# Decoder layer: gated convolution, windowed attention, convolutional feed-forward, layer norms

A Trainium2 kernel in raw Bass, and a series of changes to it. Each change is traced through the code, then its result is given.

The kernel walks five chunks of tokens, and `plan()` fixes one common order of matmul groups and side stages that every engine's program follows. SP loads weight panels into `w_raw`, ACT rounds them into `w_hi`, Pool subtracts to get `w_lo`, and PE multiplies high and low parts in three matmuls per block into PSUM banks 0 to 4. Bank 5 serves the convolution, and banks 6 and 7 serve attention and the layer norms, whose mean and variance come from matmuls with `mean8` or `mean4`. DVE and ACT take the sums out, normalise in place and keep scratch in `sq`, which attention's `prob`, `prob_t` and `v_tok` overlay. All order across engines comes from counting semaphores that the producing instruction raises.

## The inputs

The reference program's inputs, by name, type and shape:

~~~text
x_prompt: float32 [1, 2048, 1024]
x_sample: float32 [1, 32, 1024]
p_prompt: float32 [1, 1, 2048, 256]
p_sample: float32 [1, 1, 32, 256]
cache_attn_k: float32 [1, 1, 128, 2, 64]
cache_attn_v: float32 [1, 1, 128, 2, 64]
state_conv: float32 [1, 1, 30, 512]
state_ffn_conv: float32 [1, 1, 2, 5632]
w_in: float32 [1, 1024, 1792]
attn_sinks: float32 [1, 8]
conv_dw_w: float32 [1, 31, 512]
conv_dw_b: float32 [1, 512]
conv_ln_g: float32 [1, 512]
conv_ln_b: float32 [1, 512]
w_out: float32 [1, 1024, 1024]
ln1_g: float32 [1, 1024]
ln1_b: float32 [1, 1024]
w_up: float32 [1, 1024, 5632]
ffn_dw_w: float32 [1, 3, 5632]
ffn_dw_b: float32 [1, 5632]
w_down: float32 [1, 2816, 1024]
ln2_g: float32 [1, 1024]
ln2_b: float32 [1, 1024]
w_pe: float32 [1, 256, 1024]
w_pg: float32 [1, 1024, 1024]
b_pg: float32 [1, 1024]
~~~

## The kernel

This version passes the check below. Parts that the changes do not touch are left out, as marked.

~~~python
import numpy as np
import concourse.bass as bass
from concourse import mybir
F32 = mybir.dt.float32
F32R = mybir.dt.float32r
ALU = mybir.AluOpType
ACT = mybir.ActivationFunctionType
AX = mybir.AxisListType
P = 128
D_MODEL, SEQ, DEC, PAST = 1024, 2048, 32, 4096
CHUNK, HD, N_HEADS, N_KV, WINDOW = 64, 64, 8, 2, 128
ROT, THETA = HD // 4, 500000.0
ATTN_W, KV_W, CONV_W = N_HEADS * HD, N_KV * HD, D_MODEL // 2
CONV_K, FFN_K, D_FF, PLE = 31, 3, 2816, 256
EPS, ALPHA, SCALE = 1e-5, 2.0 ** 0.25, HD ** -0.5
TOKENS = SEQ + DEC
KB = D_MODEL // P
HB = ATTN_W // P
FB = D_FF // P
PB = PLE // P
HALO, FHALO = CONV_K - 1, FFN_K - 1
NEG = -1e30
LENS = [384, 448, 448, 448, 320]
NT = len(LENS)
LAST = NT - 1
STARTS = [sum(LENS[:t]) for t in range(NT)]
GAP = LENS[LAST]
SMP = GAP + FHALO
WIDTH = LENS[:LAST] + [SMP + DEC]
WM = max(WIDTH)
COLS = SEQ + FHALO + DEC
K_CACHE = CHUNK + GAP
K_SMP = K_CACHE + CHUNK
K_COLS = max(CHUNK + WM, K_SMP + DEC)
G_STATE = HALO + GAP
G_SMP = G_STATE + HALO
G_END = G_SMP + DEC
G_COLS = HALO + WM
UNITS = [-(-n // P) for n in LENS[:LAST]] + [-(-LENS[LAST] // P) + 1]
# ... lines 40 to 44 left out
PARAM_COLS = _at
GLU = list(range(2 * HB))
KVQ = list(range(2 * HB, 2 * HB + 2 + HB))
IN_K, IN_V, IN_Q = 2 * HB, 2 * HB + 1, 2 * HB + 2
LATE = [IN_K] + list(range(IN_Q, IN_Q + HB))
N_IN = IN_Q + HB
PARTS = [list(range(0, 8)), list(range(8, 16)), list(range(16, FB))]
PANEL = {"in": 0, "out": N_IN, "pg": N_IN + KB, "u": N_IN + 2 * KB, "d": N_IN + 2 * KB + 2 * FB,
         "pe": N_IN + 2 * KB + 2 * FB + 3 * KB}
PANELS = PANEL["pe"] + KB
MAIN = ("in", "out", "u", "d", "pg", "pe")
MB, WS, RS, FS, XS = 5, 4, 3, 9, 2
CONV_BANK, AUX = 5, 6
X1_LOW_BEHIND, ATT_LOW_BEHIND = (6, 10), 2 * N_IN - 1 - len(LATE) + WS - 1
RUNNING = (("ln1", 0), ("ln1", LAST))
SPREAD = (("ln2", LAST - 1),)
def plan():
    out = []
    def stage(*what):
        out.append(what)
# ... lines 65 to 99 left out
    def beside(steps):
        for what in steps:
            if type(what) is int:
                first_taps(what)
            else:
                stage(*what)
# ... lines 106 to 130 left out
    for i in range(NT):
# ... lines 132 to 143 left out
            two = {11: ("tree",), 13: ("mean", "centre"), 14: ("square",), 16: ("sqtree",), 18: ("var", "root"),
                   19: ("scale",), 21: ("affine",)}
            if i == LAST - 1:
                two = {12: ("tree",), 15: ("mean", "centre"), 16: ("square",), 17: ("sqtree",), 20: ("var", "root", "scale"),
                       21: ("affine",)}
        elif i:
            one = {0: ("mean", "centre", "square"), 1: ("sqtree",), 2: ("var", "root", "scale"), 3: ("affine",), 5: ("lo",)}
            two = {7: ("tree",)}
        else:
            one = {0: ("mean", "centre", "square"), 2: ("var", "root", "scale"), 4: ("affine", "high"), 5: ("lo",)}
            two = {}
        if i == 0:
            one = {0: ("sqtree", 0), 1: ("var", "root", "scale", "affine", 1), 2: (2, "lo"), 3: (3,), 4: (4,)}
# ... lines 157 to 164 left out
                stage(name, "ln1", i)
            for name in two.get(n, ()):
                stage(name, "ln2", i - 1)
            if 1 <= i < LAST and n in (3, 5):
                stage("x_split" if n == 3 else "x_low", i + 1)
        late = {0: [("mean",), ("centre",)], 1: [("square",)], 2: [("sqtree",)], 4: [("var",), ("root",), ("scale", 0, 1)],
                5: [("scale", 2, 3), ("affine", 0)], 6: [("affine", 1, 2)], 7: [("affine", 3)]}
        slots = [[("u", i, 2 * j), ("u", i, 2 * j + 1)] for j in range(9)]
        slots += [[("d", i, 0, 2 * k), ("d", i, 0, 2 * k + 1)] for k in range(4)]
        slots += [[("u", i, 2 * j), ("u", i, 2 * j + 1)] for j in range(9, 17)]
        slots += [[("d", i, 1, 2 * k), ("d", i, 1, 2 * k + 1)] for k in range(4)]
        slots += [[("u", i, 2 * j), ("u", i, 2 * j + 1)] for j in range(17, FB)]
        slots += [[("pg", i, m), ("pe", i, m)] for m in range(KB)]
# ... lines 178 to 212 left out
PLAN = plan()
ORDER = [e for e in PLAN if e[0] in MAIN]
NUM = {e: n for n, e in enumerate(ORDER)}
PIECED = (("cln", 0), ("ln2", LAST))
HALVES = 4
LN_NO = {e[1:]: n for n, e in enumerate([e for e in PLAN if e[0] == "tree"])}
LAST_NO = LN_NO["ln2", LAST]
LAST_ACT = 5
PIECES = [slice(k, k + 2) for k in range(0, KB, 2)]
GROUPS = len(ORDER)
assert len(NUM) == GROUPS == NT * PANELS
def cast_behind(n):
    return min(n + (WS - 1 if n < 6 else WS if n < 8 else WS + 1), GROUPS)
SUM_NO = {e: n for n, e in enumerate([e for e in LN_NO if e not in PIECED])}
assert LN_NO["cln", 0] == 0
def signals(n):
    return sum(HB if e == ("cln", 0) else len(pieces(*e)) for e in list(LN_NO)[:n])
def ready_before(t):
    return sum(len(pieces("ln1", i)) for i in range(t))
def pieces(name, t):
    return PIECES if (name, t) in RUNNING + SPREAD else [slice(0, HB if name == "cln" else KB)]
END = signals(LAST_NO)
def panel_of(e):
    return PANEL[e[0]] + (e[2] * KB + e[3] if e[0] == "d" else e[2])
def blocks_in(e):
    return len(PARTS[e[2]]) if e[0] == "d" else PB if e[0] == "pe" else KB
def f_slot(t, j):
    return (t * (FB + PB) + j) % FS
def unit_no(t, u):
    return sum(UNITS[:t]) + u
class Chain:
    def __init__(self, eng, sem):
        self.eng, self.sem, self.n = eng, sem, 0
    def step(self, ins):
        ins.then_inc(self.sem, 1)
        self.n += 1
    def wait(self):
        self.eng.wait_ge(self.sem, self.n)
def build(nc, I, O):
    sem = nc.alloc_semaphore
    at = [-(-nc.sbuf_base // 32) * 32]
    def place(name, cols, dt=F32, offset=None):
        size = int(np.prod(cols)) * 4
        if offset is None:
            offset = at[0]
            at[0] += -(-size // 32) * 32
        return nc.alloc_sbuf_tensor_at(name, [P, *cols], dt, offset=offset)
# ... lines 260 to 285 left out
    turned = place("turned", [2, WM], offset=u_base)
    xres = place("xres", [XS, WM])
    cos = place("cos", [WM])
    sin = place("sin", [WM])
    sq_base = at[0]
    sq = place("sq", [KB, WM])
    prob = place("prob", [N_HEADS, P], offset=sq_base)
    prob_t = place("prob_t", [N_HEADS, P], offset=sq_base + N_HEADS * P * 4)
    v_tok = place("v_tok", [8, P], offset=sq_base + 2 * N_HEADS * P * 4)
    small_base = sq_base + (2 * N_HEADS + 8) * P * 4
    smx, smax, snm, ssk, ssum, sesk, sden, sinv = (
        place(name, [N_HEADS], offset=small_base + 32 * n)
        for n, name in enumerate(("smx", "smax", "snm", "ssk", "ssum", "sesk", "sden", "sinv")))
    assert (2 * N_HEADS + 8) * P + 8 * N_HEADS <= KB * WM
    par = place("par", [PARAM_COLS])
    u_state = place("u_state", [2 * FB, FHALO])
    u_last = place("u_last", [2, 2 * FB, FHALO])
    ident = place("ident", [P])
    mean8 = place("mean8", [P])
    mean4 = place("mean4", [P])
    u_prev = place("u_prev", [2, 2 * FB, FHALO])
    zero = place("zero", [HB, FHALO])
    eps = place("eps", [1])
    spare = place("spare", [1])
    assert at[0] <= nc.sbuf_usable_end, (at[0], nc.sbuf_usable_end)
    ps = nc.alloc_psum_tensor("ps", [P, 8, 512], F32)
    def prm(name, k=0):
        return par[:, PARAMS[name] + k:PARAMS[name] + k + 1]
    pe_main = sem("pe_main")
    raw_in = [sem(f"raw_in{k}") for k in range(RS)]
    w_hi_done, w_lo_done = sem("w_hi_done"), sem("w_lo_done")
    first_hi, first_lo = sem("first_hi"), sem("first_lo")
    const_in, const_set, zero_set, state_in, cache_in = (
        sem(n) for n in ("const_in", "const_set", "zero_set", "state_in", "cache_in"))
    x_in = [sem("x_in0"), sem("x_in1")]
    x1_in = [sem("x1_in0"), sem("x1_in1")]
    x_hi, x_lo, x1_lo, att0_lo = sem("x_hi"), sem("x_lo"), sem("x1_lo"), sem("att0_lo")
    table_in = sem("table_in")
    xres_in = [sem(f"xres_in{k}") for k in range(XS)]
    p_in, p_hi, p_lo = sem("p_in"), sem("p_hi"), sem("p_lo")
    gate_done, glu_done, qk_done, v_done = (sem(n) for n in ("gate_done", "glu_done", "qk_done", "v_done"))
    conv_in, conv_read, conv_done, halo_done = sem("conv_in"), sem("conv_read"), sem("conv_done"), sem("halo_done")
    z_done, down_done, sig_done, ple_done, ple_added = (
        sem(n) for n in ("z_done", "down_done", "sig_done", "ple_done", "ple_added"))
    tap0_done, taps_done, silu_done, prod_done, f_hi_done, f_lo_done, kept_done = (
        sem(n) for n in ("tap0_done", "taps_done", "silu_done", "prod_done", "f_hi_done", "f_lo_done", "kept_done"))
    sum_done, mean_done, centred, sq_done, sqsum_done, var_done, std_done, scaled, affine_done = (
        sem(n) for n in ("sum_done", "mean_done", "centred", "sq_done", "sqsum_done", "var_done", "std_done", "scaled",
                         "affine_done"))
    hi_done, h_ready, mix_lo, att_hi, att_lo = (
        sem(n) for n in ("hi_done", "h_ready", "mix_lo", "att_hi", "att_lo"))
    vt_done, vtok_done, mask_set, s_done, neg_max, exp_done, prob_done, turn_done, probt_done, o_done, att_done = (
        sem(n) for n in ("vt_done", "vtok_done", "mask_set", "s_done", "neg_max", "exp_done", "prob_done", "turn_done",
                         "probt_done", "o_done", "att_done"))
    end_act, end_dve = sem("end_act"), sem("end_dve")
    last_summed, last_paired = sem("last_summed"), sem("last_paired")
    cln_weighted, cln_sigmoid_done = sem("cln_weighted"), sem("cln_sigmoid_done")
    dve_step, act_step = sem("dve_step"), sem("act_step")
    y_out, rows_out, cache_out = sem("y_out"), sem("rows_out"), sem("cache_out")
    CONSTS = 3
    low = [e[1:] for e in PLAN if e[0] == "lo"]
    hi_no = {e: sum(HB if f == ("cln", 0) else len(pieces(*f)) for f in low[:n]) for n, e in enumerate(low)}
    def bank(e):
        return NUM[e] % MB
    def computed(eng, e):
        eng.wait_ge(pe_main, NUM[e] + 1)
    def last_in(t):
        return max((e for e in ORDER if e[0:2] == ("in", t)), key=NUM.get)
# ... lines 354 to 374 left out
    def prompt_and_sample(t, prompt_at, sample_at):
        return [(0, prompt_at, LENS[t])] + ([(SMP, sample_at, DEC)] if t == LAST else [])
    def windows(t):
        return [(CHUNK * c, P) for c in range(LENS[t] // CHUNK)] + ([(K_CACHE, CHUNK + DEC)] if t == LAST else [])
    def unit(t, u):
        smp = t == LAST and u == UNITS[t] - 1
        return (DEC, CHUNK + DEC, True) if smp else (min(P, LENS[t] - u * P), P, False)
    def ln_of(name, t):
        w = WIDTH[t]
        if name == "cln":
            return a_raw[1][:, :, 0:w], a_hi[:, HB:KB, 0:w], a_lo[1][:, :, 0:w], HB, w
        if name == "ln1":
            return h_raw[:, :, 0:w], h_hi[:, :, 0:w], h_lo[:, :, 0:w], KB, w
        return res[:, :, 0:w], None, None, KB, w
    with nc.Block() as block:
        @block.sync
        def _(sp):
            def load_behind(n):
                if n == RS - 1:
                    for name, dst in (("par", par[:]), ("ident", ident[:]), ("u_state", u_state[:])):
                        sp.dma_start(dst, I[name]).then_inc(const_in, 16)
                if n == RS:
                    sp.dma_start(cos[:, 0:WIDTH[0]], I["cos"][:, 0:WIDTH[0]]).then_inc(table_in, 16)
                    sp.dma_start(sin[:, 0:WIDTH[0]], I["sin"][:, 0:WIDTH[0]]).then_inc(table_in, 16)
                for half, after in ((0, 6), (1, 8)):
                    if n == after:
                        b = slice(HB * half, HB * half + HB)
                        sp.dma_start(x1_raw[:, b, 0:WIDTH[1]],
                                     I["xT"].rearrange("(b p) t -> p b t", p=P)[:, b, STARTS[1]:STARTS[1] + WIDTH[1]]
                                     ).then_inc(x1_in[half], 16)
                if n == N_IN:
                    for m in range(XS):
                        sp.dma_start(xres[:, m, 0:WIDTH[0]], I["xT"][m * P:m * P + P, 0:WIDTH[0]]).then_inc(xres_in[m], 16)
                if n == 2 * N_IN:
                    sp.dma_start(O["ks"][:, 0:WINDOW - DEC], I["kc"][:, DEC:]).then_inc(cache_out, 16)
                    sp.dma_start(O["vs"][:, 0:WINDOW - DEC], I["vc"][:, DEC:]).then_inc(cache_out, 16)
            for n, e in enumerate(ORDER):
                if n >= RS:
                    sp.wait_ge(w_lo_done, n - RS + 1)
                if n == 1:
                    sp.wait_ge(x_in[0], 16)
                w = blocks_in(e) * P
                sp.dma_start(w_raw[:, n % RS, 0:w], I["panels"][panel_of(e), :, 0:w]).then_inc(raw_in[n % RS], 16)
                load_behind(n)
            last = LAST % 2
            sp.wait_ge(qk_done, NT * (1 + HB))
            sp.wait_ge(v_done, NT)
            sp.dma_start(O["kp"], k_ext[:, last, K_CACHE - WINDOW:K_CACHE]).then_inc(rows_out, 16)
            sp.dma_start(O["vp"], v_ext[:, last, K_CACHE - WINDOW:K_CACHE]).then_inc(rows_out, 16)
            sp.dma_start(O["ks"][:, WINDOW - DEC:], k_ext[:, last, K_SMP:K_SMP + DEC]).then_inc(rows_out, 16)
            sp.dma_start(O["vs"][:, WINDOW - DEC:], v_ext[:, last, K_SMP:K_SMP + DEC]).then_inc(rows_out, 16)
            sp.wait_ge(glu_done, NT * HB)
            sp.wait_ge(state_in, 16)
            sp.dma_start(O["glast"][:, 0], g_in[:, :, G_STATE - HALO:G_STATE]).then_inc(rows_out, 16)
            sp.dma_start(O["glast"][:, 1], g_in[:, :, G_END - HALO:G_END]).then_inc(rows_out, 16)
            sp.wait_ge(kept_done, 2 * FB)
            sp.dma_start(O["ulast"], u_last[:]).then_inc(rows_out, 16)
            y = O["yT"].rearrange("(b p) t -> p b t", p=P)
            for half in range(2):
                b = slice(HB * half, HB * half + HB)
                sp.wait_ge(end_act, LAST_ACT if half else HB)
                if half:
                    sp.wait_ge(end_dve, KB - LAST_ACT)
                for tok, c, cnt in prompt_and_sample(LAST, STARTS[LAST], SEQ)[:1 if half else 2]:
                    sp.dma_start(y[:, b, c:c + cnt], res[:, b, tok:tok + cnt]).then_inc(y_out, 16)
            sp.wait_ge(rows_out, 7 * 16)
            sp.wait_ge(cache_out, 2 * 16)
            sp.wait_ge(y_out, 16 * (NT + 3))
        @block.gpsimd
        def _(pool):
            pool.memset(zero[:], 0.0).then_inc(zero_set, 1)
            pool.memset(k_ext[:, 0, 0:CHUNK], 0.0)
            pool.memset(v_ext[:, 0, 0:CHUNK], 0.0)
            pool.memset(g_in[:, :, 0:HALO], 0.0)
            pool.memset(mean8[:], 1.0 / D_MODEL)
            pool.memset(mean4[:], 1.0 / CONV_W)
            pool.memset(eps[:], EPS).then_inc(const_set, 1)
            for n, e in enumerate(ORDER):
                w = blocks_in(e) * P
                pool.wait_ge(w_hi_done if n else first_hi, n + 1)
                for half, c in enumerate((slice(0, w // 2), slice(w // 2, w))):
                    if n == 0 and half:
                        pool.wait_ge(w_hi_done, 1)
                    ins = pool.tensor_tensor(w_lo[:, n % WS, c], w_raw[:, n % RS, c], w_hi[:, n % WS, c].bitcast(F32),
                                             ALU.subtract)
                    if n == 0 and half == 0:
                        ins.then_inc(first_lo, 1)
                ins.then_inc(w_lo_done, 1)
                for half, panel in enumerate(X1_LOW_BEHIND):
                    if n == panel:
                        pool.wait_ge(x_hi, 3 + half)
                        for b in range(HB * half, HB * half + HB):
                            pool.tensor_tensor(f_lo[:, b, 0:WIDTH[1]], x1_raw[:, b, 0:WIDTH[1]],
                                               f_hi[:, b, 0:WIDTH[1]].bitcast(F32), ALU.subtract).then_inc(x1_lo, 1)
                if n == ATT_LOW_BEHIND:
                    pool.wait_ge(att_hi, 1)
                    for b in range(HB):
                        pool.tensor_tensor(a_lo[0][:, b, 0:WIDTH[0]], a_raw[0][:, b, 0:WIDTH[0]],
                                           a_hi[:, b, 0:WIDTH[0]].bitcast(F32), ALU.subtract).then_inc(att0_lo, 1)
        @block.tensor
        def _(pe):
            def ready(e):
# ... lines 477 to 486 left out
                elif kind == "u" and k == 0:
                    pe.wait_ge(h_ready, ready_before(t) + (1 if ("ln1", t) in RUNNING else len(pieces("ln1", t))))
                elif kind == "d" and e[3] == 0:
                    pe.wait_ge(f_lo_done, t * FB + PARTS[k][-1] + 1)
# ... lines 491 to 513 left out
            def multiply(n, k, x, out, first, last):
                sl, c, (hi, lo) = n % WS, slice(k * P, k * P + P), x
                pe.matmul(out, w_hi[:, sl, c], hi, start=first, stop=False)
                pe.matmul(out, w_hi[:, sl, c], lo, start=False, stop=False)
                return pe.matmul(out, w_lo[:, sl, c], hi, start=False, stop=last)
            def group(e):
                n = NUM[e]
                done = HB if e[0] == "out" and e[1] == 0 and e[2] < HALVES else 0
                pe.wait_ge(w_lo_done if n else first_lo, n + 1)
                ready(e)
                if n >= MB:
                    taken(pe, ORDER[n - MB])
                xs, w = operands(e)
                first = FHALO if e[0] == "u" else 0
                out = ps[:, n % MB, first:first + w]
                for k in range(done, len(xs)):
                    if n == 0 and k == HB:
                        pe.wait_ge(w_lo_done, 1)
                        pe.wait_ge(x_lo, 2)
                    if e == ("out", 0, 0):
                        pe.wait_ge(mix_lo, k - HB + 1)
                    if e[0] == "u" and e[2] == 0 and ("ln1", e[1]) in RUNNING and k % 2 == 0:
                        pe.wait_ge(h_ready, ready_before(e[1]) + k // 2 + 1)
                    mm = multiply(n, k, xs[k], out, k == 0, k == len(xs) - 1)
                mm.then_inc(pe_main, 1)
            def values_by_token(t):
                pe.wait_ge(v_done, t + 1)
                if t == LAST:
                    pe.wait_ge(cache_in, 32)
                if t == 0:
                    pe.wait_ge(const_in, 16 * CONSTS)
                    pe.wait_ge(const_set, 1)
                else:
                    before = LN_NO["ln2", t - 2] if t >= 2 else LN_NO["ln1", 0]
                    pe.wait_ge(scaled, signals(before + 1))
                for n, (c, keys) in enumerate(windows(t)):
                    mm = pe.transpose(ps[0:keys, AUX + n // 4, n % 4 * P:n % 4 * P + P], v_ext[:, t % 2, c:c + keys], ident[:])
                mm.then_inc(vt_done, 1)
            def scores(t, u):
                rows, keys, smp = unit(t, u)
# ... lines 554 to 561 left out
                for h in range(HB):
                    for kv in range(N_KV):
# ... lines 564 to 568 left out
                        for ab in range(rows // CHUNK):
                            none = CHUNK if first and ab == 0 else 0
                            c = u * P + ab * CHUNK
                            mm = pe.matmul(ps[CHUNK * ab:CHUNK * ab + CHUNK, AUX + kv, h * P + none:(h + 1) * P],
                                           q[r, h, c:c + CHUNK], k_ext[r, t % 2, c + none:c + P],
                                           start=True, stop=True)
                mm.then_inc(s_done, 1)
            def turn(t, u):
                rows, keys, smp = unit(t, u)
                pe.wait_ge(prob_done, unit_no(t, u) + 1)
                for h in range(N_HEADS):
                    mm = pe.transpose(ps[0:keys, AUX + h // HB, h % HB * P:h % HB * P + rows], prob[0:rows, h, 0:keys],
                                      ident[0:rows, 0:rows])
                mm.then_inc(turn_done, 1)
            def mixed(t, u):
                rows, keys, smp = unit(t, u)
# ... lines 585 to 587 left out
                for kv in range(N_KV):
                    for ab in range(rows // n):
                        mm = pe.matmul(ps[HD * kv:HD * kv + HD, AUX, ab * HB * CHUNK:ab * HB * CHUNK + HB * n],
                                       v_tok[0:keys, window + ab, HD * kv:HD * kv + HD],
                                       prob_t[0:keys, HB * kv:HB * kv + HB, CHUNK * ab:CHUNK * ab + n],
                                       start=True, stop=True)
                mm.then_inc(o_done, 1)
            def mean(name, t, done, arrived, b):
                ones = mean4 if name == "cln" else mean8
                pe.wait_ge(arrived, SUM_NO[name, t] + 1)
                pe.matmul(ps[:, b, 0:WIDTH[t]], ones[:], sq[:, 0, 0:WIDTH[t]], start=True, stop=True).then_inc(done, 1)
            def first_mean(lo, hi):
                w = WIDTH[0]
                if lo == 0:
                    pe.wait_ge(att_done, unit_no(0, UNITS[0]))
                pe.wait_ge(conv_done, hi)
                for c in range(lo, hi):
                    mm = pe.matmul(ps[:, AUX, 0:w], mean4[:], a_raw[1][:, c, 0:w], start=c == 0, stop=c == HB - 1)
                if hi == HB:
                    mm.then_inc(mean_done, 1)
            def first_variance():
                w = WIDTH[0]
                for c in range(HB):
                    pe.wait_ge(sq_done, c + 1)
                    mm = pe.matmul(ps[:, AUX + 1, 0:w], mean4[:], sq[:, c, 0:w], start=c == 0, stop=c == HB - 1)
                mm.then_inc(var_done, 1)
            def last_mean():
                w = WIDTH[LAST]
                pe.wait_ge(scaled, END)
                pe.wait_ge(last_summed, 1)
                pe.matmul(ps[:, AUX, 0:w], mean8[:], sq[:, 0, 0:w], start=True, stop=False)
                pe.wait_ge(down_done, (LAST * 3 + 3) * KB)
                pe.matmul(ps[:, AUX, 0:w], mean8[:], res[:, KB - 1, 0:w], start=False, stop=True).then_inc(mean_done, 1)
            def last_variance():
                w = WIDTH[LAST]
                for n in range(len(PIECES)):
                    if n == 0:
                        pe.wait_ge(sq_done, END + 1)
                    else:
                        pe.wait_ge(last_paired, n)
                    for k in ((0, 1) if n == 0 else (2 * n,)):
                        mm = pe.matmul(ps[:, AUX + 1, 0:w], mean8[:], sq[:, k, 0:w], start=k == 0, stop=k == KB - 2)
                mm.then_inc(var_done, 1)
            for e in PLAN:
                if e[0] in MAIN:
                    group(e)
                elif e[0] == "out_half":
                    out_half(e[1])
                elif e[0] == "first_mean":
                    first_mean(*e[1:])
# ... lines 638 to 656 left out
        def _(act):
            steps = Chain(act, act_step)
            def cast(n):
                w = blocks_in(ORDER[n]) * P
                act.wait_ge(raw_in[n % RS], 16 * (n // RS + 1))
                if n >= WS:
                    act.wait_ge(pe_main, n - WS + 1)
                act.copy(w_hi[:, n % WS, 0:w], w_raw[:, n % RS, 0:w]).then_inc(w_hi_done, 1)
            def load_x(t):
                src = I["xT"].rearrange("(b p) t -> p b t", p=P)[:, :, STARTS[t]:STARTS[t] + WIDTH[t]]
                if t:
                    computed(act, ("out", t - 1, KB - 1))
                for k in range(2):
                    act.dma_start(a_raw[k][:, :, 0:WIDTH[t]], src[:, HB * k:HB * k + HB]).then_inc(x_in[k], 16)
                if t == LAST:
                    act.wait_ge(halo_done, LAST * HB)
                    act.dma_start(g_in[:, :, G_STATE:G_SMP], I["g_state"]).then_inc(state_in, 16)
                    act.wait_ge(att_done, unit_no(LAST - 1, 0))
                    act.dma_start(k_ext[:, t % 2, K_CACHE:K_SMP], I["kc"][:, WINDOW - CHUNK:]).then_inc(cache_in, 16)
                    act.dma_start(v_ext[:, t % 2, K_CACHE:K_SMP], I["vc"][:, WINDOW - CHUNK:]).then_inc(cache_in, 16)
            def split_x(t, *halves):
                w = WIDTH[t]
                if t == 1:
                    for k in halves:
                        act.wait_ge(x1_in[k], 16)
                        b = slice(HB * k, HB * k + HB)
                        act.copy(f_hi[:, b, 0:w], x1_raw[:, b, 0:w]).then_inc(x_hi, 1)
                else:
                    for k in halves or range(2):
                        act.wait_ge(x_in[k], 16 * max(1, t))
                        act.copy(a_hi[:, HB * k:HB * k + HB, 0:w], a_raw[k][:, :, 0:w]).then_inc(x_hi, 1)
            def load_table(t):
                w = WIDTH[t]
                act.wait_ge(qk_done, t * (1 + HB))
                act.dma_start(cos[:, 0:w], I["cos"][:, STARTS[t]:STARTS[t] + w]).then_inc(table_in, 16)
                act.dma_start(sin[:, 0:w], I["sin"][:, STARTS[t]:STARTS[t] + w]).then_inc(table_in, 16)
# ... lines 693 to 759 left out
            def silu(t, j):
                n = t * FB + j
                act.wait_ge(taps_done, 2 * n + 2)
                act.activation(ps[:, bank(("u", t, 2 * j + 1)), 0:WIDTH[t]], u_out[:, n % 2, 0, 0:WIDTH[t]], ACT.Silu
                               ).then_inc(silu_done, 1)
            def f_high(t, j):
                n, s = t * FB + j, t * (FB + PB) + j - FS
                act.wait_ge(prod_done, n + 1)
                slot_read(s)
                act.copy(f_hi[:, f_slot(t, j), 0:WIDTH[t]], ps[:, bank(("u", t, 2 * j + 1)), 0:WIDTH[t]]).then_inc(f_hi_done, 1)
# ... lines 770 to 777 left out
            def load_p(t):
                for k in range(PB):
                    act.wait_ge(z_done, (t + 1) * KB)
                    act.dma_start(xres[:, k, 0:WIDTH[t]],
                                  I["pT"][k * P:k * P + P, STARTS[t]:STARTS[t] + WIDTH[t]]).then_inc(p_in, 16)
            def split_p(t):
                act.wait_ge(p_in, 16 * PB * (t + 1))
                for k in range(PB):
                    slot_read(t * (FB + PB) + FB + k - FS)
                    ins = act.copy(f_hi[:, f_slot(t, FB + k), 0:WIDTH[t]], xres[:, k, 0:WIDTH[t]])
                ins.then_inc(p_hi, 1)
# ... lines 789 to 814 left out
            def take_turned(t, u):
                rows, keys, smp = unit(t, u)
                act.wait_ge(turn_done, unit_no(t, u) + 1)
                for b in range(2):
                    ins = act.copy(prob_t[0:keys, HB * b:HB * b + HB, 0:rows],
                                   ps[0:keys, AUX + b, :].rearrange("p (h q) -> p h q", h=HB)[:, :, 0:rows])
                ins.then_inc(probt_done, 1)
# ... lines 822 to 835 left out
            def split_attention(t):
                act.wait_ge(att_done, unit_no(t, UNITS[t]))
                act.copy(a_hi[:, 0:HB, 0:WIDTH[t]], a_raw[0][:, :, 0:WIDTH[t]]).then_inc(att_hi, 1)
            def squares(name, t):
                z, hi, lo, nb, w = ln_of(name, t)
                for n, b in enumerate(pieces(name, t)):
                    act.wait_ge(centred, signals(LN_NO[name, t]) + n + 1)
                    act.activation(sq[:, b, 0:w], z[:, b, :], ACT.Square).then_inc(sq_done, 1)
            def load_functions(func):
                steps.wait()
                steps.step(act.activation(spare[:, 0:1], eps[:, 0:1], func))
            def root(name, t):
                n, w = LN_NO[name, t], WIDTH[t]
                if (name, t) in RUNNING:
                    load_functions(ACT.Sqrt)
                act.wait_ge(var_done, n + 1)
                act.activation(ps[:, AUX + 1, 0:w], ps[:, AUX + 1, 0:w], ACT.Sqrt, bias=eps[:, 0:1]).then_inc(std_done, 1)
            def high(name, t):
                z, hi, lo, nb, w = ln_of(name, t)
                act.wait_ge(affine_done, signals(LN_NO[name, t]) + 1)
                act.copy(hi, z).then_inc(hi_done, 1)
            def cln_sigmoid(t):
                z, hi, lo, nb, w = ln_of("cln", t)
                act.wait_ge(cln_weighted, t)
                act.activation(sq[:, 0:HB, 0:w], z, ACT.Sigmoid).then_inc(cln_sigmoid_done, 1)
            def affine(name, t, *some):
                z, hi, lo, nb, w = ln_of(name, t)
                func = ACT.Identity
# ... lines 864 to 867 left out
                for n in some or range(len(parts)):
                    b = parts[n]
                    act.wait_ge(scaled, before + n + 1)
                    for k in range(b.start, b.stop):
                        r = z[:, k, :]
# ... lines 873 to 882 left out
            def first_norm():
                w = WIDTH[0]
                for c in range(HB):
                    act.wait_ge(centred, c + 1)
                    act.activation(sq[:, c, 0:w], a_raw[1][:, c, 0:w], ACT.Square).then_inc(sq_done, 1)
                load_functions(ACT.Sqrt)
                act.wait_ge(var_done, 1)
                act.activation(ps[:, AUX + 1, 0:w], ps[:, AUX + 1, 0:w], ACT.Sqrt, bias=eps[:, 0:1]).then_inc(std_done, 1)
                load_functions(ACT.Silu)
                for c in range(HB):
                    r = a_raw[1][:, c, 0:w]
                    act.wait_ge(scaled, c + 1)
                    act.activation(r, r, ACT.Silu, bias=prm("cln_b", c), scale=prm("cln_g", c)).then_inc(affine_done, 1)
                    act.wait_ge(affine_done, c + 1)
                    act.copy(a_hi[:, HB + c, 0:w], r).then_inc(hi_done, 1)
            def last_norm():
                w = WIDTH[LAST]
                for n, b in enumerate(PIECES):
                    act.wait_ge(centred, END + n + 1)
                    act.activation(sq[:, b, 0:w], res[:, b, 0:w], ACT.Square).then_inc(sq_done, 1)
                load_functions(ACT.Sqrt)
                act.wait_ge(var_done, LAST_NO + 1)
                act.activation(ps[:, AUX + 1, 0:w], ps[:, AUX + 1, 0:w], ACT.Sqrt, bias=eps[:, 0:1]).then_inc(std_done, 1)
                load_functions(ACT.Identity)
                for k in range(LAST_ACT):
                    r = res[:, k, 0:w]
                    act.wait_ge(scaled, END + k // 2 + 1)
                    act.activation(r, r, ACT.Identity, bias=prm("ln2_b", k), scale=prm("ln2_g", k)).then_inc(end_act, 1)
                act.wait_ge(end_act, LAST_ACT)
                act.wait_ge(end_dve, KB - LAST_ACT)
                y = O["yT"].rearrange("(b p) t -> p b t", p=P)
                act.dma_start(y[:, HB:KB, SEQ:SEQ + DEC], res[:, HB:KB, SMP:SMP + DEC]).then_inc(y_out, 16)
            load_x(0)
            act.wait_ge(const_set, 1)
            steps.step(act.activation(spare[:, 0:1], eps[:, 0:1], ACT.Sigmoid))
            w = HB * P
            act.wait_ge(raw_in[0], 16)
            act.copy(w_hi[:, 0, 0:w], w_raw[:, 0, 0:w]).then_inc(first_hi, 1)
            split_x(0, 0)
            act.copy(w_hi[:, 0, w:2 * w], w_raw[:, 0, w:2 * w]).then_inc(w_hi_done, 1)
            split_x(0, 1)
            for n in range(1, cast_behind(0)):
                cast(n)
            for e in PLAN:
# ... lines 927 to 966 left out
                elif what == "mixed":
                    take_mixed(*e[1:])
                elif what == "att_split":
                    split_attention(e[1])
                elif what == "square":
                    squares(*e[1:])
                elif what == "root":
                    root(*e[1:])
                elif what == "affine":
                    affine(*e[1:])
                elif what == "cln_sigmoid":
                    cln_sigmoid(e[2])
                elif what == "last_norm":
# ... lines 980 to 985 left out
        def _(dve):
            own = Chain(dve, dve_step)
            def split_x(t):
                w = WIDTH[t]
                for k in range(2):
                    dve.wait_ge(x_hi, 2 * t + 1 + k)
                    ins = dve.tensor_tensor(a_lo[k][:, :, 0:w], a_raw[k][:, :, 0:w],
                                            a_hi[:, HB * k:HB * k + HB, 0:w].bitcast(F32), ALU.subtract)
                    if t == 0 and k == 0:
                        ins.then_inc(x_lo, 1)
                ins.then_inc(x_lo, 1)
# ... lines 997 to 1029 left out
            def take_out(e):
                _, t, m = e
                w, n = WIDTH[t], t * KB + m
                computed(dve, e)
                dve.wait_ge(xres_in[n % XS], 16 * (n // XS + 1))
                dve.scalar_tensor_tensor(h_raw[:, m, 0:w], xres[:, n % XS, 0:w], ALPHA, ps[:, bank(e), 0:w],
                                         ALU.mult, ALU.add).then_inc(z_done, 1)
# ... lines 1037 to 1045 left out
            def product(t, j):
                n, w = t * FB + j, WIDTH[t]
                dve.wait_ge(silu_done, n + 1)
                dve.wait_ge(taps_done, 2 * n + 2)
                both = ps[:, bank(("u", t, 2 * j + 1)), 0:w]
                dve.tensor_tensor(both, both, u_out[:, n % 2, 1, 0:w], ALU.mult).then_inc(prod_done, 1)
            def f_low(t, j):
                n, w, s = t * FB + j, WIDTH[t], f_slot(t, j)
                dve.wait_ge(f_hi_done, n + 1)
                dve.tensor_tensor(f_lo[:, s, 0:w], ps[:, bank(("u", t, 2 * j + 1)), 0:w], f_hi[:, s, 0:w].bitcast(F32),
                                  ALU.subtract).then_inc(f_lo_done, 1)
            def split_p(t):
                dve.wait_ge(p_hi, t + 1)
                for k in range(PB):
                    s, w = f_slot(t, FB + k), WIDTH[t]
                    ins = dve.tensor_tensor(f_lo[:, s, 0:w], xres[:, k, 0:w], f_hi[:, s, 0:w].bitcast(F32), ALU.subtract)
                ins.then_inc(p_lo, 1)
# ... lines 1063 to 1076 left out
            def add_low(t):
                w = WIDTH[t]
                dve.wait_ge(down_done, (t * 3 + 1) * KB)
                own.step(dve.scalar_tensor_tensor(res[:, :, 0:w], h_lo[:, :, 0:w].bitcast(F32), ALPHA,
                                                  res[:, :, 0:w], ALU.mult, ALU.add))
# ... lines 1082 to 1157 left out
            def split_attention(t):
                dve.wait_ge(att_hi, t + 1)
                w = WIDTH[t]
                dve.tensor_tensor(a_lo[0][:, :, 0:w], a_raw[0][:, :, 0:w], a_hi[:, 0:HB, 0:w].bitcast(F32), ALU.subtract
                                  ).then_inc(att_lo, 1)
# ... lines 1163 to 1186 left out
            def centre(name, t):
                z, hi, lo, nb, w = ln_of(name, t)
                dve.wait_ge(mean_done, LN_NO[name, t] + 1)
                for b in pieces(name, t):
                    mean = ps[:, AUX, 0:w].unsqueeze(1).broadcast_to([P, b.stop - b.start, w])
                    dve.tensor_tensor(z[:, b, :], z[:, b, :], mean, ALU.subtract).then_inc(centred, 1)
# ... lines 1193 to 1244 left out
            def cln_inverse(t):
                std = ps[:, AUX + 1, 0:WIDTH[t]]
                dve.wait_ge(std_done, LN_NO["cln", t] + 1)
                own.step(dve.reciprocal(std, std))
            def cln_affine(t):
                z, hi, lo, nb, w = ln_of("cln", t)
                dve.wait_ge(scaled, signals(LN_NO["cln", t]) + 1)
                for c in range(HB):
                    ins = dve.tensor_scalar(z[:, c, :], z[:, c, :], prm("cln_g", c), prm("cln_b", c), ALU.mult, ALU.add)
                ins.then_inc(cln_weighted, 1)
            def cln_product(t):
                z, hi, lo, nb, w = ln_of("cln", t)
                dve.wait_ge(cln_sigmoid_done, t)
                dve.wait_ge(cln_weighted, t)
                dve.tensor_tensor(z, z, sq[:, 0:HB, 0:w], ALU.mult).then_inc(affine_done, 1)
            def rest(name, t):
                z, hi, lo, nb, w = ln_of(name, t)
                for n, b in enumerate(pieces(name, t)):
                    dve.wait_ge(hi_done, hi_no[name, t] + n + 1)
                    dve.tensor_tensor(lo[:, b, :], z[:, b, :], hi[:, b, :].bitcast(F32), ALU.subtract
                                      ).then_inc(mix_lo if name == "cln" else h_ready, 1)
            def first_norm():
# ... lines 1267 to 1273 left out
                own.step(dve.reciprocal(std, std))
                own.wait()
                dve.wait_ge(centred, HB)
                for c in range(HB):
                    z = a_raw[1][:, c, 0:w]
                    dve.tensor_tensor(z, z, std, ALU.mult).then_inc(scaled, 1)
                for c in range(HB):
                    dve.wait_ge(hi_done, c + 1)
                    dve.tensor_tensor(a_lo[1][:, c, 0:w], a_raw[1][:, c, 0:w], a_hi[:, HB + c, 0:w].bitcast(F32), ALU.subtract
                                      ).then_inc(mix_lo, 1)
            def last_norm():
                w = WIDTH[LAST]
                dve.wait_ge(mean_done, LAST_NO + 1)
                for b in PIECES:
                    z = res[:, b, 0:w]
                    dve.tensor_tensor(z, z, ps[:, AUX, 0:w].unsqueeze(1).broadcast_to([P, 2, w]), ALU.subtract
                                      ).then_inc(centred, 1)
                for n in range(1, len(PIECES)):
                    dve.wait_ge(sq_done, END + n + 1)
                    dve.tensor_tensor(sq[:, 2 * n, 0:w], sq[:, 2 * n, 0:w], sq[:, 2 * n + 1, 0:w], ALU.add
                                      ).then_inc(last_paired, 1)
                dve.wait_ge(std_done, LAST_NO + 1)
                std = ps[:, AUX + 1, 0:w]
                own.step(dve.reciprocal(std, std))
                own.wait()
                dve.wait_ge(centred, END + len(PIECES))
                for b in PIECES:
                    z = res[:, b, 0:w]
                    dve.tensor_tensor(z, z, std.unsqueeze(1).broadcast_to([P, 2, w]), ALU.mult).then_inc(scaled, 1)
                dve.wait_ge(scaled, END + len(PIECES))
                for k in range(LAST_ACT, KB):
                    r = res[:, k, 0:w]
                    dve.tensor_scalar(r, r, prm("ln2_g", k), prm("ln2_b", k), ALU.mult, ALU.add).then_inc(end_dve, 1)
            split_x(0)
            dve.wait_ge(const_in, 16 * CONSTS)
# ... lines 1309 to 1371 left out
SHUFFLE = [p + ROT // 2 if p < ROT // 2 else p - ROT // 2 if p < ROT else p for p in range(32)]
UP_ORDER = [b for j in range(FB) for b in (j, FB + j)]
def column_panel(w, cols):
    w = w[:, cols]
    p = w.reshape(-1, P, P).transpose(1, 0, 2).reshape(P, -1)
    return np.pad(p, ((0, 0), (0, D_MODEL - p.shape[1])))
# ... lines 1378 to 1405 left out
def with_gap(v):
    return np.concatenate([v[:, :SEQ], np.zeros((v.shape[0], FHALO), np.float32), v[:, SEQ:]], 1)
def blocks_of(v):
    return v.reshape(-1, P).T
def kernel(**inputs):
# ... lines 1411 to 1434 left out
    ins = {k: nc.dram_tensor(f"in_{k}", v.shape, mybir.dt.from_np(v.dtype), kind="ExternalInput").ap() for k, v in arrays.items()}
    outs = {k: nc.dram_tensor(f"out_{k}", v, F32, kind="ExternalOutput").ap() for k, v in shapes.items()}
# ... lines 1437 to 1447 left out
~~~

## The check

Each version is built for the chip and then run in the instruction-level simulator with its race detector on. The run must end, and the outputs must be finite and agree with the reference within bounds. A version can fail by a data race (a PSUM bank conflict among them), a semaphore race, a deadlock, NaN or inf, wrong values, a read of memory that it has not written, or a refusal by the build. The simulator fills memory that was never written with NaN and refuses most reads of bytes that still belong to an earlier tile.

## Change 1, to the kernel above

~~~diff
--- before.py
+++ after.py
@@ -147,7 +147,8 @@
                 two = {12: ("tree",), 15: ("mean", "centre"), 16: ("square",), 17: ("sqtree",), 20: ("var", "root", "scale"),
                        21: ("affine",)}
         elif i:
-            one = {0: ("mean", "centre", "square"), 1: ("sqtree",), 2: ("var", "root", "scale"), 3: ("affine",), 5: ("lo",)}
+            one = {0: ("mean", "centre", "square"), 1: ("sqtree",), 2: ("sqrt_table",), 3: ("var", "root", "scale"),
+                   4: ("affine",), 5: ("lo",)}
             two = {7: ("tree",)}
         else:
             one = {0: ("mean", "centre", "square"), 2: ("var", "root", "scale"), 4: ("affine", "high"), 5: ("lo",)}
@@ -219,6 +220,10 @@
 LAST_NO = LN_NO["ln2", LAST]
 LAST_ACT = 5
 PIECES = [slice(k, k + 2) for k in range(0, KB, 2)]
+ROWS = 32
+QUARTER = -(-WIDTH[LAST] // (P // ROWS))
+QUARTERS = [g * QUARTER for g in range(P // ROWS)]
+assert QUARTER * len(QUARTERS) <= WM
 GROUPS = len(ORDER)
 assert len(NUM) == GROUPS == NT * PANELS
 def cast_behind(n):
@@ -306,6 +311,7 @@
     u_prev = place("u_prev", [2, 2 * FB, FHALO])
     zero = place("zero", [HB, FHALO])
     eps = place("eps", [1])
+    eps_low = place("eps_low", [1])
     spare = place("spare", [1])
     assert at[0] <= nc.sbuf_usable_end, (at[0], nc.sbuf_usable_end)
     ps = nc.alloc_psum_tensor("ps", [P, 8, 512], F32)
@@ -339,6 +345,7 @@
                          "probt_done", "o_done", "att_done"))
     end_act, end_dve = sem("end_act"), sem("end_dve")
     last_summed, last_paired = sem("last_summed"), sem("last_paired")
+    last_inverse, last_spread = sem("last_inverse"), sem("last_spread")
     cln_weighted, cln_sigmoid_done = sem("cln_weighted"), sem("cln_sigmoid_done")
     dve_step, act_step = sem("dve_step"), sem("act_step")
     y_out, rows_out, cache_out = sem("y_out"), sem("rows_out"), sem("cache_out")
@@ -448,6 +455,7 @@
             pool.memset(g_in[:, :, 0:HALO], 0.0)
             pool.memset(mean8[:], 1.0 / D_MODEL)
             pool.memset(mean4[:], 1.0 / CONV_W)
+            pool.memset(eps_low[:], EPS / D_MODEL ** 2)
             pool.memset(eps[:], EPS).then_inc(const_set, 1)
             for n, e in enumerate(ORDER):
                 w = blocks_in(e) * P
@@ -619,15 +627,21 @@
                 pe.wait_ge(down_done, (LAST * 3 + 3) * KB)
                 pe.matmul(ps[:, AUX, 0:w], mean8[:], res[:, KB - 1, 0:w], start=False, stop=True).then_inc(mean_done, 1)
             def last_variance():
-                w = WIDTH[LAST]
                 for n in range(len(PIECES)):
                     if n == 0:
                         pe.wait_ge(sq_done, END + 1)
                     else:
                         pe.wait_ge(last_paired, n)
                     for k in ((0, 1) if n == 0 else (2 * n,)):
-                        mm = pe.matmul(ps[:, AUX + 1, 0:w], mean8[:], sq[:, k, 0:w], start=k == 0, stop=k == KB - 2)
+                        for g, c in enumerate(QUARTERS):
+                            mm = pe.matmul(ps[ROWS * g:ROWS * g + ROWS, AUX + 1, 0:QUARTER], mean8[:, 0:ROWS],
+                                           sq[:, k, c:c + QUARTER], start=k == 0, stop=k == KB - 2)
                 mm.then_inc(var_done, 1)
+                pe.wait_ge(last_inverse, 1)
+                for g in range(len(QUARTERS)):
+                    mm = pe.matmul(ps[:, g, 0:QUARTER], mean8[ROWS * g:ROWS * g + 1, :],
+                                   sq[ROWS * g:ROWS * g + 1, 1, 0:QUARTER], start=True, stop=True)
+                mm.then_inc(last_spread, 1)
             for e in PLAN:
                 if e[0] in MAIN:
                     group(e)
@@ -846,7 +860,7 @@
                 steps.step(act.activation(spare[:, 0:1], eps[:, 0:1], func))
             def root(name, t):
                 n, w = LN_NO[name, t], WIDTH[t]
-                if (name, t) in RUNNING:
+                if (name, t) == ("ln1", 0):
                     load_functions(ACT.Sqrt)
                 act.wait_ge(var_done, n + 1)
                 act.activation(ps[:, AUX + 1, 0:w], ps[:, AUX + 1, 0:w], ACT.Sqrt, bias=eps[:, 0:1]).then_inc(std_done, 1)
@@ -902,7 +916,8 @@
                     act.activation(sq[:, b, 0:w], res[:, b, 0:w], ACT.Square).then_inc(sq_done, 1)
                 load_functions(ACT.Sqrt)
                 act.wait_ge(var_done, LAST_NO + 1)
-                act.activation(ps[:, AUX + 1, 0:w], ps[:, AUX + 1, 0:w], ACT.Sqrt, bias=eps[:, 0:1]).then_inc(std_done, 1)
+                act.activation(ps[:, AUX + 1, 0:QUARTER], ps[:, AUX + 1, 0:QUARTER], ACT.Sqrt, bias=eps_low[:, 0:1],
+                               scale=1.0 / D_MODEL ** 2).then_inc(std_done, 1)
                 load_functions(ACT.Identity)
                 for k in range(LAST_ACT):
                     r = res[:, k, 0:w]
@@ -970,6 +985,8 @@
                     split_attention(e[1])
                 elif what == "square":
                     squares(*e[1:])
+                elif what == "sqrt_table":
+                    load_functions(ACT.Sqrt)
                 elif what == "root":
                     root(*e[1:])
                 elif what == "affine":
@@ -1293,13 +1310,14 @@
                     dve.tensor_tensor(sq[:, 2 * n, 0:w], sq[:, 2 * n, 0:w], sq[:, 2 * n + 1, 0:w], ALU.add
                                       ).then_inc(last_paired, 1)
                 dve.wait_ge(std_done, LAST_NO + 1)
-                std = ps[:, AUX + 1, 0:w]
-                own.step(dve.reciprocal(std, std))
-                own.wait()
+                dve.reciprocal(sq[:, 1, 0:QUARTER], ps[:, AUX + 1, 0:QUARTER]).then_inc(last_inverse, 1)
                 dve.wait_ge(centred, END + len(PIECES))
+                dve.wait_ge(last_spread, 1)
+                parts = len(QUARTERS)
+                std = ps[:, 0:parts, 0:QUARTER].unsqueeze(1).broadcast_to([P, 2, parts, QUARTER])
                 for b in PIECES:
-                    z = res[:, b, 0:w]
-                    dve.tensor_tensor(z, z, std.unsqueeze(1).broadcast_to([P, 2, w]), ALU.mult).then_inc(scaled, 1)
+                    z = res[:, b, 0:parts * QUARTER].rearrange("p b (g c) -> p b g c", g=parts)
+                    dve.tensor_tensor(z, z, std, ALU.mult).then_inc(scaled, 1)
                 dve.wait_ge(scaled, END + len(PIECES))
                 for k in range(LAST_ACT, KB):
                     r = res[:, k, 0:w]
~~~

The change computes the last variance in four partition groups of `QUARTER` columns, spreads its inverse by matmul into banks 0 to 3, and stages `sqrt_table` apart from `root`. Two things are to be checked: whether the columns past `WIDTH[LAST]` touched in `sq` and `res` are written and free, and whether banks 0 to 3 have no pending reader when `last_variance` writes the spread.

`WIDTH[LAST]` is 354, so `QUARTER` is 89, the quarters start at 0, 89, 178 and 267, and the last ends at 356; `WM` is 448. The `late` stages name four pieces and are those of `("ln2", LAST - 1)`, the norm in `SPREAD`, for which chunk 4's `two` stages just `tree`; they sit in chunk 4's feed-forward slots, after its attention used `prob`. There `squares` fills all eight rows of `sq` 448 wide, so columns 354 and 355 are written and finite. In `res` they hold chunk 3. `y_out` at 16 * (NT + 3) leaves one store per earlier chunk, so the DMA that frees columns 0:354 frees these two, and chunk 4's stores end at `SMP + DEC` = 354.

The spread waits `last_inverse`, behind `mean_done`; `last_mean` waits `down_done` at (4 * 3 + 3) * 8 = 120, every d group. `res` is complete then, so the bank sums feeding it have been read.

In bank 7 the four accumulations lie in separate quadrants, which the Trainium skill's "PSUM — Partial Sum Buffer" calls independent. Pool sets `eps_low` before the `eps` memset that raises `const_set`, and `mean8`'s 1/1024 cancels the scaled root.

Verdict: it passes the check.

Result: the version passed the check.

## Change 2, on top of change 1

~~~diff
--- before.py
+++ after.py
@@ -147,8 +147,7 @@
                 two = {12: ("tree",), 15: ("mean", "centre"), 16: ("square",), 17: ("sqtree",), 20: ("var", "root", "scale"),
                        21: ("affine",)}
         elif i:
-            one = {0: ("mean", "centre", "square"), 1: ("sqtree",), 2: ("sqrt_table",), 3: ("var", "root", "scale"),
-                   4: ("affine",), 5: ("lo",)}
+            one = {0: ("mean", "centre", "square"), 1: ("sqtree",), 2: ("var", "root", "scale"), 3: ("affine",), 5: ("lo",)}
             two = {7: ("tree",)}
         else:
             one = {0: ("mean", "centre", "square"), 2: ("var", "root", "scale"), 4: ("affine", "high"), 5: ("lo",)}
@@ -169,7 +168,7 @@
             if 1 <= i < LAST and n in (3, 5):
                 stage("x_split" if n == 3 else "x_low", i + 1)
         late = {0: [("mean",), ("centre",)], 1: [("square",)], 2: [("sqtree",)], 4: [("var",), ("root",), ("scale", 0, 1)],
-                5: [("scale", 2, 3), ("affine", 0)], 6: [("affine", 1, 2)], 7: [("affine", 3)]}
+                5: [("scale", 2, 3), ("affine", 0)], 6: [("affine", 1)], 8: [("affine", 2, 3)]}
         slots = [[("u", i, 2 * j), ("u", i, 2 * j + 1)] for j in range(9)]
         slots += [[("d", i, 0, 2 * k), ("d", i, 0, 2 * k + 1)] for k in range(4)]
         slots += [[("u", i, 2 * j), ("u", i, 2 * j + 1)] for j in range(9, 17)]
~~~

The change removes the `sqrt_table` stage, restores the earlier slots of `var`, `root`, `scale` and `affine`, and moves `late` affine pieces 2 and 3 to slot 8. Two things are to be checked: whether `root` for `("ln1", LAST)` gets a correct Sqrt without a `load_functions` call, and whether the moved pieces of `res` are finished and stored before the next chunk writes `res`.

`load_functions` runs an activation on `eps` into `spare`, and no printed line reads `spare`. The Sqrt in `root` names its own function and its own bias `eps`, and waits `var_done` at `n + 1`. The Trainium skill's "ScalarE: Activation LUTs" says that a back-end pass puts a table load before every activation that needs one. The result of `root` for `("ln1", LAST)` therefore does not hang on the removed call. The remaining `sqrt_table` branch has no plan entry to fire it, and `steps` counts only calls that are issued, so its waits still match.

`late` still names pieces 0, 1, 2 and 3 once each and in that order, so the semaphore counts are unchanged. `("scale", 2, 3)` stays at slot 5, and `affine` waits `scaled` at `before + n + 1`, which DVE has raised by slot 8. Slots 0 to 8 are the u groups for j 0 to 8; slots 9 to 12 are d part 0, whose sums are chunk 4's first writes into `res`. Slot 8 is still ahead of them in every engine's order, so the pieces finish, any wait on `y_out` that guards those writes still covers the store of chunk 3, and no wait points backwards.

Verdict: it passes the check.

Result: the version passed the check.

## Change 3, to the kernel above

~~~diff
--- before.py
+++ after.py
@@ -451,18 +451,18 @@
             pool.memset(eps[:], EPS).then_inc(const_set, 1)
             for n, e in enumerate(ORDER):
                 w = blocks_in(e) * P
-                pool.wait_ge(w_hi_done if n else first_hi, n + 1)
+                pool.wait_ge(w_hi_done if n >= 2 else first_hi, n + 1)
                 for half, c in enumerate((slice(0, w // 2), slice(w // 2, w))):
-                    if n == 0 and half:
-                        pool.wait_ge(w_hi_done, 1)
+                    if n < 2 and half:
+                        pool.wait_ge(w_hi_done, n + 1)
                     ins = pool.tensor_tensor(w_lo[:, n % WS, c], w_raw[:, n % RS, c], w_hi[:, n % WS, c].bitcast(F32),
                                              ALU.subtract)
-                    if n == 0 and half == 0:
+                    if n < 2 and half == 0:
                         ins.then_inc(first_lo, 1)
                 ins.then_inc(w_lo_done, 1)
                 for half, panel in enumerate(X1_LOW_BEHIND):
                     if n == panel:
-                        pool.wait_ge(x_hi, 3 + half)
+                        pool.wait_ge(x_hi, 1 + half)
                         for b in range(HB * half, HB * half + HB):
                             pool.tensor_tensor(f_lo[:, b, 0:WIDTH[1]], x1_raw[:, b, 0:WIDTH[1]],
                                                f_hi[:, b, 0:WIDTH[1]].bitcast(F32), ALU.subtract).then_inc(x1_lo, 1)
@@ -666,7 +666,7 @@
                 src = I["xT"].rearrange("(b p) t -> p b t", p=P)[:, :, STARTS[t]:STARTS[t] + WIDTH[t]]
                 if t:
                     computed(act, ("out", t - 1, KB - 1))
-                for k in range(2):
+                for k in range(2 if t else 0):
                     act.dma_start(a_raw[k][:, :, 0:WIDTH[t]], src[:, HB * k:HB * k + HB]).then_inc(x_in[k], 16)
                 if t == LAST:
                     act.wait_ge(halo_done, LAST * HB)
~~~

Pool now takes the first two panels in halves behind `first_hi`, waits for lower values of `x_hi` before making `x1_lo`, and `load_x(0)` issues no `a_raw` loads. Two things are to be checked: whether `first_hi` reaches 2 for Pool's wait at panel 1, and whether `a_raw` is filled and `x_in` raised for chunk 0 before their users wait.

`first_hi` has one increment, on ACT's copy of the first half of panel 0. Pool's wait for panel 1 is now `first_hi` at 2, which nothing supplies. Pool would stop there, but it must first pass panel 0's second half, which waits `w_hi_done` at 1.

`load_x(0)` now loops over `range(0)`, so no DMA fills `a_raw` for chunk 0 and `x_in[0]` stays at 0. ACT raises `first_hi` to 1 and enters `split_x(0, 0)`, which waits `x_in[0]` at 16 * max(1, 0) = 16. ACT parks there, ahead of the copy that raises `w_hi_done`. Pool subtracts panel 0's first half and parks on `w_hi_done` at 1. SP issues panel 0 and parks at n = 1 on the same `x_in[0]`. DVE's `split_x(0)` waits `x_hi` at 1, which ACT never reaches, so PE gets no `x_lo` from DVE, and no `w_lo_done` from the parked Pool. Nothing can move: deadlock.

A third fault lies further on. `x_hi` at 1 and 2 means chunk 0's split, so Pool could read `f_hi` before chunk 1 is in it, but panel 6 is never reached.

Verdict: it deadlocks.

Result: the version deadlocked.

~~~text
DeadlockException: Deadlock detected!
simulate(): machine quiescent with 50 timeline(s) still parked — deadlock:
  core 0 I-102: parked on SemWait { wait: SyncWait { sync_type: semaphore, id: 113, ant_name: Some("x_in0"), wait_mode: sem_ge_imm, wait_value: Some(16), wait_reg: None }, receive_overhead_ns: 0 }
  core 0 I-1202: parked on SemWait { wait: SyncWait { sync_type: semaphore, id: 104, ant_name: Some("w_hi_done"), wait_mode: sem_ge_imm, wait_value: Some(1), wait_reg: None }, receive_overhead_ns: 35 }
  core 0 I-1204: parked on DeviceAcquire { device: Engine { engine: Pool, component: WAIT_STAGE }, role: OTHER, parts: DeviceParts { mask: 65535, mode: 0 } }
  core 0 I-1206: parked on DeviceAcquire { device: Engine { engine: Pool, component: WAIT_STAGE }, role: OTHER, parts: DeviceParts { mask: 65535, mode: 0 } }
[cut]
~~~

## Change 4, on top of change 1

~~~diff
--- before.py
+++ after.py
@@ -169,7 +169,7 @@
             if 1 <= i < LAST and n in (3, 5):
                 stage("x_split" if n == 3 else "x_low", i + 1)
         late = {0: [("mean",), ("centre",)], 1: [("square",)], 2: [("sqtree",)], 4: [("var",), ("root",), ("scale", 0, 1)],
-                5: [("scale", 2, 3), ("affine", 0)], 6: [("affine", 1, 2)], 7: [("affine", 3)]}
+                5: [("scale", 2, 3), ("affine", 0)], 6: [("affine", 1)], 8: [("affine", 2, 3)]}
         slots = [[("u", i, 2 * j), ("u", i, 2 * j + 1)] for j in range(9)]
         slots += [[("d", i, 0, 2 * k), ("d", i, 0, 2 * k + 1)] for k in range(4)]
         slots += [[("u", i, 2 * j), ("u", i, 2 * j + 1)] for j in range(9, 17)]
@@ -222,8 +222,7 @@
 PIECES = [slice(k, k + 2) for k in range(0, KB, 2)]
 ROWS = 32
 QUARTER = -(-WIDTH[LAST] // (P // ROWS))
-QUARTERS = [g * QUARTER for g in range(P // ROWS)]
-assert QUARTER * len(QUARTERS) <= WM
+QUARTERS = [min(g * QUARTER, WIDTH[LAST] - QUARTER) for g in range(P // ROWS)]
 GROUPS = len(ORDER)
 assert len(NUM) == GROUPS == NT * PANELS
 def cast_behind(n):
@@ -1313,11 +1312,10 @@
                 dve.reciprocal(sq[:, 1, 0:QUARTER], ps[:, AUX + 1, 0:QUARTER]).then_inc(last_inverse, 1)
                 dve.wait_ge(centred, END + len(PIECES))
                 dve.wait_ge(last_spread, 1)
-                parts = len(QUARTERS)
-                std = ps[:, 0:parts, 0:QUARTER].unsqueeze(1).broadcast_to([P, 2, parts, QUARTER])
+                std = ps[:, AUX, 0:w]
                 for b in PIECES:
-                    z = res[:, b, 0:parts * QUARTER].rearrange("p b (g c) -> p b g c", g=parts)
-                    dve.tensor_tensor(z, z, std, ALU.mult).then_inc(scaled, 1)
+                    z = res[:, b, 0:w]
+                    dve.tensor_tensor(z, z, std.unsqueeze(1).broadcast_to([P, 2, w]), ALU.mult).then_inc(scaled, 1)
                 dve.wait_ge(scaled, END + len(PIECES))
                 for k in range(LAST_ACT, KB):
                     r = res[:, k, 0:w]
~~~

The change starts the last quarter early enough to end at `WIDTH[LAST]`, makes DVE's `last_norm` scale by `ps[:, AUX, 0:w]`, and moves two `late` affine pieces to slot 8. Two things are to be checked: whether `ps[:, AUX, 0:w]` holds the spread inverse when `last_norm` reads it, and whether the moved affine pieces finish before `res` is next written.

`last_variance` writes the spread inverse with `ps[:, g, 0:QUARTER]` for g from 0 to 3, so it lies in banks 0 to 3. `AUX` is bank 6. Its 354 columns were written by the two matmuls of `last_mean` and were read by `centre`'s counterpart in `last_norm`, which subtracts `ps[:, AUX, 0:w]`. No printed line writes bank 6 after that. The wait on `last_spread` passes, yet `std = ps[:, AUX, 0:w]` is the mean. Each centred `res` element is multiplied by its token's mean and not by the inverse deviation. The bytes are written and ordered, so no memory rule is broken; the numbers are wrong.

The quarters start at 0, 89, 178 and 265 and stay inside 354. Columns 265 and 266 are computed twice, in separate quadrants, without harm. The moved affine pieces sit at slot 8, behind `("scale", 2, 3)` at slot 5 and ahead of d part 0 at slots 9 to 12, so chunk 3 is safe.

The damage is confined to chunk 4: prompt tokens from 1728 on and the 32 sample tokens fail the comparison with the reference.

Verdict: it gives wrong values.

Result: the version gave wrong values.

~~~text
output 0 (1, 2048, 1024): relative error 5.201e-01 (under 2e-2 is asked for); farthest at (0, 1857, 521): 36.251953125 for -30.103290557861328
output 1 (1, 32, 1024): relative error 1.299e+00 (under 2e-2 is asked for); farthest at (0, 2, 243): 19.32655143737793 for -35.5512809753418
output 2 (1, 1, 128, 2, 64): relative error 4.299e-07 (under 2e-2 is asked for); farthest at (0, 0, 96, 1, 11): -0.46358752250671387 for -0.4635850191116333
output 3 (1, 1, 128, 2, 64): relative error 4.320e-07 (under 2e-2 is asked for); farthest at (0, 0, 126, 0, 29): -3.6042163372039795 for -3.604213237762451
output 4 (1, 1, 30, 512): relative error 5.091e-07 (under 2e-2 is asked for); farthest at (0, 0, 10, 432): -1.1383905410766602 for -1.1383880376815796
[cut]
~~~
